# A change to a kernel

A Trainium2 kernel in raw Bass. Each change is traced through the code before it is run; then its result is given, and at the end why.

## The inputs

From the reference program:

~~~python
D_MODEL = 1024
BATCH = 1
SEQ = 512
DEPTH = 1
DEC_BATCH = 8
DEC_SEQ = 8
PAST_LEN = 256
PAGE_SIZE = 128
N_HEADS = 8
HEAD_DIM = 64
ATT_WIDTH = N_HEADS * HEAD_DIM
D_SSM = D_MODEL // 2
GROUP_CH = 16
N_GROUPS = D_SSM // GROUP_CH
SSM_STATE = 64
D_FF = 4 * D_MODEL
PLE_DIM = 256
Q_BLOCK = 128
RMS_EPS = 1e-6
DT_MIN = 1e-3
DT_MAX = 1e-1
SB_BIAS_INIT = -6.0
IN_WIDTH = 3 * ATT_WIDTH + D_SSM + 2 * D_MODEL
kernel_name = "hybrid_s5_stickbreaking_decoder_step"
~~~

The reference program's inputs, by name, type and shape:

~~~text
x_prompt: float32 [1, 512, 1024]
x_sample: float32 [8, 8, 1024]
p_prompt: float32 [1, 1, 512, 256]
p_sample: float32 [1, 8, 8, 256]
cache_k: float32 [1, 20, 128, 8, 64]
cache_v: float32 [1, 20, 128, 8, 64]
state_ssm: float32 [1, 8, 32, 64, 2]
page_table: int32 [8, 2]
g_mix: float32 [1, 1024]
w_in: float32 [1, 1024, 4096]
g_q: float32 [1, 64]
g_k: float32 [1, 64]
sb_bias: float32 [1, 8]
w_attn_out: float32 [1, 512, 1024]
ssm_a_re: float32 [1, 32, 64]
ssm_a_im: float32 [1, 32, 64]
ssm_log_dt: float32 [1, 32]
ssm_b_re: float32 [1, 32, 64, 16]
ssm_b_im: float32 [1, 32, 64, 16]
ssm_c_re: float32 [1, 32, 16, 64]
ssm_c_im: float32 [1, 32, 16, 64]
ssm_d: float32 [1, 512]
w_glu_val: float32 [1, 512, 1024]
w_glu_gate: float32 [1, 512, 1024]
w_out: float32 [1, 1024, 1024]
g_mlp: float32 [1, 1024]
w_up: float32 [1, 1024, 4096]
w_down: float32 [1, 4096, 1024]
g_ple: float32 [1, 1024]
w_ple: float32 [1, 256, 1024]
w_ple_gate: float32 [1, 1024, 1024]
~~~

## The kernel

This version passes the check below. Parts that the changes do not touch are left out, as marked.

~~~python
from contextlib import ExitStack
import numpy as np
import concourse.bass as bass
from concourse import mybir
ALU = mybir.AluOpType
ACT = mybir.ActivationFunctionType
F32 = mybir.dt.float32
F32R = mybir.dt.float32r
I32 = mybir.dt.int32
P = 128
D = 1024
KT = D // P
TP = 512
SB, ST = 8, 8
TS = SB * ST
T = TP + TS
HT = T // 2
H, HD = 8, 64
AW = H * HD
AT = AW // P
NPG, PG = 2, 128
DFF = 4096
PLE = 256
G, GC, NS = 32, 16, 64
GP = G // 2
CH = 8
NCH = T // CH
NPC = TP // CH
EPS = 1e-6
NPAGE, NVNEW = 10, 4
UW = 1024
NRAW, NSPLIT = 5, 3
TOK = [(128 * i, 128) for i in range(4)] + [(TP, TS)]
PI = float(np.pi)
# ... lines 35 to 37 left out
MAGIC = 12582912.0
ZOFF = {0: 0, 1: 512, 3: 896, 2: 1024}
ZW = 1280
SZW = 3 * 512
# ... lines 42 to 59 left out
DENSE = 4
LASTBANK = 6
def schedule_of(units):
    ev, jobs, uses = [], {}, [0] * 7
    n, dense = [0], [0]
    def job(name, place):
        jobs[name] = (place, uses[place])
        uses[place] += 1
    def dense_job(name):
        job(name, DENSE + dense[0] % 2)
        dense[0] += 1
    def event(*name, place=None):
        ev.append(name)
        if place is not None:
            job(name if len(name) > 1 else name[0], place)
    def unit(k=1):
        for _ in range(k):
            event("unit", n[0])
            for j in range(units[n[0]][3]):
                dense_job(("m", n[0], j))
            n[0] += 1
# ... lines 81 to 133 left out
    unit(4)
    for t in range(5):
        event("vout", t, place=t % 4)
    jobs["z_before"] = tuple(uses[:6])
    event("pairqk", 0)
    event("z", 0)
    event("z", 1)
    event("pairqk", 1)
    event("lsplit", 0)
    for h in range(H):
        if h % 2 == 0:
            event("pairv", h // 2)
        event("cum", h)
        if h < H - 1:
            event("lsplit", h + 1)
        event("wsplit", h)
        if h + 2 < H:
            event("z", h + 2)
            if h % 2 and h + 3 < H:
                event("pairqk", (h + 3) // 2)
        event("av", h, place=LASTBANK if h % 2 else 3)
    event("sz")
    for j in range(SB * NPG):
        event("skt", j)
        dense_job(("skt", j))
        if j == 7:
            unit()
    event("sl")
    unit(3)
    event("lsplit", H)
    event("scum")
    event("ysplit")
    unit()
    event("sav", place=3)
    event("merge")
# ... lines 169 to 209 left out
class Count:
    def __init__(self):
        self.made, self.waited, self.last = {}, {}, None
    def up(self, sem):
        self.made[sem] = self.made.get(sem, 0) + 1
        self.last = (sem, self.made[sem])
        return sem
    def upto(self, sem, count):
        self.last = (sem, count)
        return sem
    def next(self, sem):
        self.waited[sem] = self.waited.get(sem, 0) + 1
        return self.waited[sem]
def build(nc, i, o):
# ... lines 224 to 226 left out
    with ctx:
        def semaphore(name):
            return ctx.enter_context(nc.semaphore(name))
        def ring(name, slots):
            return [semaphore(f"{name}{slot}") for slot in range(slots)]
        ident_ready = semaphore("ident_ready")
        consts_ready = semaphore("consts_ready")
        gmix_in = semaphore("gmix_in")
        params_in = semaphore("params_in")
        sd_ready = semaphore("sd_ready")
        xn_ready = semaphore("xn_ready")
        h_hi = semaphore("h_hi")
        h_lo = semaphore("h_lo")
        w_hi = semaphore("w_hi")
        w_lo = semaphore("w_lo")
        act_hi = semaphore("act_hi")
        act_lo = semaphore("act_lo")
        sq_ready = semaphore("sq_ready")
        sq_used = semaphore("sq_used")
        nrm_ready = semaphore("nrm_ready")
        dt_ready = semaphore("dt_ready")
        theta_ready = semaphore("theta_ready")
        trig_ready = semaphore("trig_ready")
        s5_powers = semaphore("s5_powers")
        s5_bb = semaphore("s5_bb")
        ca_ready = semaphore("ca_ready")
        gnat_ready = semaphore("gnat_ready")
        vs_ready = semaphore("vs_ready")
        vs_spilled = semaphore("vs_spilled")
        t_in = semaphore("t_in")
        scanned = semaphore("scanned")
        fo_ready = semaphore("fo_ready")
        qk_hi = semaphore("qk_hi")
        qk_lo = semaphore("qk_lo")
        v_hi = semaphore("v_hi")
        v_lo = semaphore("v_lo")
        z_ready = semaphore("z_ready")
        z_abs = semaphore("z_abs")
        l_ready = semaphore("l_ready")
        L_raw = semaphore("L_raw")
        L_masked = semaphore("L_masked")
        L_hi = semaphore("L_hi")
        L_ready = semaphore("L_ready")
        cum_ready = semaphore("cum_ready")
        z_free = semaphore("z_free")
        w_masked = semaphore("w_masked")
        W_hi = semaphore("W_hi")
        w_ready = semaphore("w_ready")
        o_hi = semaphore("o_hi")
        table_in = semaphore("table_in")
        brow_in = semaphore("brow_in")
        qb_ready = semaphore("qb_ready")
        kt_used = semaphore("kt_used")
        vb_used = semaphore("vb_used")
        y_hi = semaphore("y_hi")
        y_lo = semaphore("y_lo")
        gl_sig = semaphore("gl_sig")
        mg_ready = semaphore("mg_ready")
        mg_hi = semaphore("mg_hi")
        mg_lo = semaphore("mg_lo")
        mg_done = semaphore("mg_done")
        xf_ready = semaphore("xf_ready")
        ms_sq = semaphore("ms_sq")
        ms_used = semaphore("ms_used")
        hs_ready = semaphore("hs_ready")
        hid_hi = semaphore("hid_hi")
        hid_lo = semaphore("hid_lo")
        pT_hi = semaphore("pT_hi")
        ysg_ready = semaphore("ysg_ready")
        yf_ready = semaphore("yf_ready")
        stored = semaphore("stored")
        act_steps = semaphore("act_steps")
        dve_steps = semaphore("dve_steps")
        pool_steps = semaphore("pool_steps")
# ... lines 301 to 311 left out
        def sb(name, shape, dt=F32):
            return ctx.enter_context(nc.sbuf_tensor(name, shape, dt))
# ... lines 314 to 323 left out
        bias = sb("bias", [P, H])
# ... lines 325 to 328 left out
        def placed(offset, name, shape, dt=F32):
            with ExitStack() as s:
                if offset:
                    s.enter_context(nc.sbuf_tensor(f"below_{name}", [P, offset // 4], F32))
                return s.enter_context(nc.sbuf_tensor(name, shape, dt))
        yact = placed(0, "yact", [P, AT, T])
        oT = [placed(9216 * (1 + n), f"oT{n}", [P, AT, T], F32R) for n in range(2)]
        qk = placed(27648, "qk", [P, 2, AT, T])
# ... lines 337 to 345 left out
        UT = placed(58880, "UT", [P, G, NCH])
# ... lines 347 to 349 left out
        CA = placed(77312, "CA", [P, 2, GP, CH + 1, GC])
        GT = placed(95744, "GT", [P, 2, GP, P])
        Tm = placed(95744, "Tm", [P, G, P])
        at = 112128
        def small(name, shape, dt=F32):
            nonlocal at
            t = placed(at, name, shape, dt)
            at += 4 * int(np.prod(shape[1:]))
            return t
# ... lines 359 to 381 left out
        khi, klo, qhi, qlo, vhi, vlo = pr
        Lsp, t1, t2 = [], [], []
# ... lines 384 to 392 left out
        pti = placed(122368, "pti", [1, SB * NPG], I32)
# ... lines 394 to 398 left out
        R = placed(0, "R", [P, KT, T])
# ... lines 400 to 413 left out
        banks = ctx.enter_context(nc.psum_tensor("banks", [P, 4, 512], F32))
        dense = ctx.enter_context(nc.psum_tensor("dense", [P, 2, 2, 512], F32))
        gates_d = nc.dram_tensor("gates_spill", [16, P, T], F32, kind="Internal").ap()
        vs_d = nc.dram_tensor("vs_spill", [GC, G, P], F32, kind="Internal").ap()
        def bank(job):
            if jobs[job][0] == LASTBANK:
                return dense[:, 1, 1, :]
            return banks[:, jobs[job][0], :]
        def dplace(job):
            return dense[:, jobs[job][0] - DENSE]
        def prod(job):
            return dplace(job)[:, :, 0:HT]
        def halves(ap):
            return ap.rearrange("p (a n) -> p a n", a=2)
        def f32(ap):
            return ap.bitcast(F32)
        def wsrc(u):
            kind, m, nk, nm = units[u]
            name, row, col = {
                "q": ("w_in", 0, 0), "k": ("w_in", 0, AW), "v": ("w_in", 0, 2 * AW), "u": ("w_in", 0, 3 * AW),
                "gate": ("w_in", 0, 4 * AW), "attn": ("w_attn_out", 0, 0), "val": ("w_glu_val", 0, 0),
                "glu": ("w_glu_gate", 0, 0), "out": ("w_out", 0, 0), "up": ("w_up", 0, 0),
                "down": ("w_down", 512 * (m // 8), 0), "ple": ("w_ple", 0, 0), "pgate": ("w_ple_gate", 0, 0)}[kind]
            col += 128 * (m % 8 if kind == "down" else m)
            w = i[name][0][row:row + 128 * nk, col:col + 128 * nm]
            return w.rearrange("(k p) m -> p k m", p=P)
        def wview(t, slot, u):
            return t[:, slot, :].rearrange("p (k m) -> p k m", k=units[u][2])
        def last_job(u):
            return ("m", u, units[u][3] - 1)
        FIRST = {}
        for n, u in enumerate(units):
            FIRST.setdefault(u[0], n)
        def full_of(job):
            return psum_full[jobs[job][0]]
        def free_of(job):
            return psum_free[jobs[job][0]]
        def full(job):
            return full_of(job), jobs[job][1] + 1
        def read(job):
            return free_of(job), jobs[job][1] + 1
        def used_before(job):
            return jobs[job][1] > 0
        def free(job):
            return free_of(job), jobs[job][1]
# ... lines 459 to 482 left out
            def weights(u):
                if u >= NRAW:
                    sync.wait_ge(w_lo, u - NRAW + 1)
                dst = wview(wraw, u % NRAW, u)
                sync.dma_start(dst, wsrc(u)).then_inc(raw_in[u % NRAW], 16)
            def tokens(t):
                t0, n = TOK[t]
                src = i["x_prompt"][0][t0:t0 + n, :] if t < 4 else i["x_sample"].rearrange("b s d -> (b s) d")
                sync.dma_start(xtok[0:n, t, :], src).then_inc(x_in[t], 16)
            def load_page(n):
                j, cache = n % (SB * NPG), i["cache_k" if n < SB * NPG else "cache_v"]
                page = sync.value_load(pti[0:1, j:j + 1], min_val=0, max_val=cache.shape[1] - 1)
                sync.dma_start(pages[:, n % NPAGE, :],
                               cache[0][bass.ds(page, 1)].rearrange("a r h d -> (a r) (h d)")).then_inc(page_in[n % NPAGE], 16)
# ... lines 497 to 514 left out
        N_PARAMS = 13 + 2 * 5
        @block.gpsimd
        def _(pool):
            count = Count()
            out_dmas = [0]
            def store(dst, src):
                pool.dma_start(dst, src).then_inc(stored, 16)
                out_dmas[0] += 1
            def tt(out, in0, in1, op):
                return nc.gpsimd.tensor_tensor(out=out, in0=in0, in1=in1, op=op)
# ... lines 525 to 557 left out
            def powers(lo, hi, n, part, step=1):
                v = pw_[:, part, lo:hi, :].rearrange("q k p -> q p k")
                if step < 0:
                    v = v[:, :, ::-1]
                return v.unsqueeze(3).to_broadcast([P, GP, n, GC])
            def gates_in(j):
                for slot in range(2):
                    pool.wait_ge(gate_out[slot], 16 * (j + 5))
                for which in range(2):
                    src = gates_d[8 * which + 2 * j:8 * which + 2 * j + 2].rearrange("m p t -> p m t")
                    pool.dma_start(gl[:, j % 2, which], src).then_inc(gl_in[j % 2], 16)
            def load_vnew(b):
                pool.dma_start(vnew[:, b % NVNEW, :], vtok[ST * b:ST * b + ST, 4, :]).then_inc(vnew_in[b % NVNEW], 16)
            def load_x2(t):
                t0, n = TOK[t]
                src = i["x_prompt"][0][t0:t0 + n, :] if t < 4 else i["x_sample"].rearrange("b s d -> (b s) d")
                pool.dma_start(xtok2[0:n, t % 2, :], src).then_inc(x2_in[t % 2], 16)
            def load_p(t):
                t0, n = TOK[t]
                src = i["p_prompt"][0, 0][t0:t0 + n, :] if t < 4 else i["p_sample"][0].rearrange("b s d -> (b s) d")
                pool.dma_start(ptok[0:n, t % 2, :], src).then_inc(p_in[t % 2], 16)
            for e in schedule:
                k, a = e[0], e[1:]
                if k == "s5big" and a[0] == 0:
# ... lines 582 to 588 left out
                    pool.wait_ge(*count.last)
                    tt(CA[:, 0], tm[0][:], tm[1][:], ALU.subtract).then_inc(count.up(pool_steps), 1)
                    pool.wait_ge(*count.last)
                    tt(tm[0][:], prr, ci, ALU.mult).then_inc(count.up(pool_steps), 1)
                    tt(tm[1][:], pri, cr, ALU.mult).then_inc(count.up(pool_steps), 1)
                    pool.wait_ge(*count.last)
                    tt(tm[0][:], tm[0][:], tm[1][:], ALU.add).then_inc(count.up(pool_steps), 1)
                    pool.wait_ge(*count.last)
                    nc.gpsimd.tensor_scalar(CA[:, 1], tm[0][:], -1.0, None, ALU.mult).then_inc(count.up(ca_ready), 1)
                    pool.wait_ge(*count.last)
                if k == "s5big":
# ... lines 600 to 612 left out
                    nc.gpsimd.tensor_tensor(out=gnat[:], in0=tm[0][:, :, 0:CH, :], in1=tm[1][:, :, 0:CH, :],
                                           op=ALU.subtract if part == 0 else ALU.add).then_inc(count.up(gnat_ready), 1)
                elif k == "vd":
                    pool.wait_ge(vs_ready, 1)
# ... lines 617 to 624 left out
                elif k == "tload":
                    for p in range(2):
                        for n in range(4):
                            pool.wait_ge(*full(("s", n, p)))
                    nc.gpsimd.memset(Tm[:], 0.0).then_inc(count.up(pool_steps), 1)
                    pool.wait_ge(*count.last)
                    pool.wait_ge(vs_spilled, 16)
                    for n in range(CH):
                        pool.dma_start(Tm[GC * n:GC * n + GC, :, GC * n:P],
                                      vs_d[:, :, 0:P - GC * n]).then_inc(t_in, 16)
                elif k == "pairqk" and a[0] == 0:
                    pool.dma_start(pti[:, :], i["page_table"].rearrange("b (n o) -> o (b n)", o=1)).then_inc(table_in, 16)
                elif k == "sfinal":
                    pool.wait_ge(*read("sfinal"))
                    store(o["ssm_sample"].rearrange("a b (p g) s i -> (a b p) (g s i)", g=2), sst[:, 0, :])
                    store(o["ssm_prompt"].rearrange("a b (p g) s i -> (a b p) (g s i)", g=2), sst[0:GP, 1, :])
                elif k == "vout":
                    t = a[0]
                    t0, n = TOK[t]
                    pool.wait_ge(*read(("vout", t)))
                    store(o["v_prompt"].rearrange("a b s h d -> (a b s) (h d)")[t0:t0 + n, :] if t < 4
                          else o["v_sample"].rearrange("a b s h d -> (a b s) (h d)"), vtok[0:n, t, :])
                elif k == "unit" and units[a[0]][0] == "gate":
                    m = units[a[0]][1]
                    pool.wait_ge(*read(("m", a[0], 0)))
                    pool.dma_start(gates_d[m], gst[:, m % 2, :]).then_inc(gate_out[m % 2], 16)
                elif k == "z":
                    pool.wait_ge(L_raw, a[0] + 1)
                    for b in range(4):
                        v = t2[a[0] % 2][:, ZOFF[b]:ZOFF[b] + P]
                        nc.gpsimd.affine_select(out=v, in_=v, compare_op=ALU.is_gt, fill=0.0, base=0,
                                                pattern=[[1, P]], channel_multiplier=-1).then_inc(count.up(L_masked), 1)
                elif k == "cum":
# ... lines 658 to 661 left out
                                                pattern=[[1, P]], channel_multiplier=-1).then_inc(count.up(w_masked), 1)
                elif k == "sz":
                    pool.dma_start(sbr[:, :], i["sb_bias"]).then_inc(brow_in, 16)
                    pool.wait_ge(*full(("av", H - 1)))
                    for b in range(NVNEW):
                        load_vnew(b)
                elif k == "sl":
                    pool.wait_ge(L_raw, H + 1)
                    v = t2[0][0:ST, 1024:SZW].rearrange("p (c t) -> p c t", t=ST)
                    nc.gpsimd.affine_select(out=v, in_=v, compare_op=ALU.is_gt, fill=0.0, base=0,
                                            pattern=[[0, 64], [1, ST]], channel_multiplier=-1).then_inc(count.up(L_masked), 1)
                elif k == "scum":
                    pool.wait_ge(z_free, H + 1)
# ... lines 675 to 712 left out
            pool.wait_ge(stored, 16 * out_dmas[0])
        def piece_list(h):
            return [(P, 0, ZW)] if h < H else [(P, 0, 1024), (ST, 1024, SZW)]
        def zflat(h, rows, c0, c1):
            if h % 2:
                return dense[0:rows, :, :, :].rearrange("p a b c -> p (a b c)")[:, c0:c1]
            return banks[0:rows, 0:3, :].rearrange("p b c -> p (b c)")[:, c0:c1]
        def sample_out(h2):
            v = bank("sav").rearrange("q (b p h t) -> q h p b t", b=SB, p=AT, h=2)
            return v[64 * h2:64 * h2 + 64, h2]
        def sample_cols(t, h2):
            return t[64 * h2:64 * h2 + 64, :, TP:T].rearrange("q p (b t) -> q p b t", t=ST)
        @block.scalar
        def _(scalar):
            count = Count()
            def split(u):
                if u >= len(units):
                    return
                scalar.wait_ge(raw_in[u % NRAW], 16 * (u // NRAW + 1))
                if u >= NSPLIT:
                    scalar.wait_ge(*full(last_job(u - NSPLIT)))
                nc.scalar.copy(whi[:, u % NSPLIT, :], wraw[:, u % NRAW, :]).then_inc(count.up(w_hi), 1)
            def feed(m, w):
                scalar.wait_ge(xf_ready, count.next(xf_ready))
                nc.scalar.copy(act[0][:, m, :], xf[:, m % 2, :]).then_inc(count.up(act_hi), 1)
                if m >= 2:
                    scalar.wait_ge(ms_used, (KT - 1) * (w - 1) + m - 1)
                elif w == 2:
                    scalar.wait_ge(*full(("ms", 0, "b")))
                nc.scalar.activation(sq[:, m % 2, :], R[:, m, :], ACT.Square).then_inc(count.up(ms_sq), 1)
# ... lines 743 to 799 left out
            for e in schedule:
# ... lines 801 to 822 left out
                elif k == "s5small":
# ... lines 824 to 829 left out
                    scalar.wait_ge(*count.last)
                    nc.scalar.activation(ta[3][:], ta[0][:], ACT.Sin, scale=-1.0, bias=halfpi[:, :]).then_inc(
                        count.up(trig_ready), 1)
                elif k == "unit":
                    unit_out(a[0])
                    split(a[0] + NSPLIT)
                elif k == "qkrstd":
                    for half in range(2):
                        scalar.wait_ge(*full(f"qs{half}"))
                        nc.scalar.activation(nrm[:, HT * half:HT * half + HT], banks[0:16, half, 0:HT], ACT.Sqrt,
                                                 scale=1.0 / HD, bias=eps[0:16, :]).then_inc(count.upto(*read(f"qs{half}")), 1)
                elif k in ("kout", "vout"):
                    t = a[0]
# ... lines 843 to 847 left out
                    dst = kst[0:n, t % 2, :] if k == "kout" else vtok[0:n, t, :]
                    nc.scalar.copy(dst, bank(e)[0:n, :]).then_inc(count.upto(*read(e)), 1)
                elif k == "ut":
                    q, half = a
# ... lines 852 to 870 left out
                elif k == "yt":
                    q, half = a
                    scalar.wait_ge(*full(e))
                    dst = yact[:, q, :].rearrange("p (n j) -> p j n", j=CH)[:, 4 * half:4 * half + 4, :]
                    nc.scalar.activation(dst, bank(e)[:, 0:4 * NCH].rearrange("p (j n) -> p j n", j=4),
                                             ACT.Gelu_apprx_tanh).then_inc(count.upto(*read(e)), 1)
                elif k == "pairqk":
                    p = a[0]
                    if p:
                        scalar.wait_ge(z_ready, 2 * p)
                    else:
                        scalar.wait_ge(*read(("vout", 3)))
                        scalar.wait_ge(*read(("vout", 4)))
                    nc.scalar.copy(khi[:], qk[:, 1, p, 0:TP]).then_inc(count.up(qk_hi), 1)
                    nc.scalar.copy(qhi[:], qk[:, 0, p, 0:TP]).then_inc(count.up(qk_hi), 1)
                elif k == "pairv":
                    p = a[0]
                    if p:
                        scalar.wait_ge(*full(("av", 2 * p - 1)))
                    nc.scalar.copy(vhi[:].rearrange("s (b c) -> s b c", b=4),
                                   vtok[:, 0:4, P * p:P * p + P]).then_inc(count.up(v_hi), 1)
                elif k in ("z", "sl"):
                    h = a[0] if k == "z" else H
                    t = t1[h % 2]
                    scalar.wait_ge(z_abs, h + 1)
                    for rows, c0, c1 in piece_list(h):
                        nc.scalar.activation(t[0:rows, c0:c1], t[0:rows, c0:c1], ACT.Exp).then_inc(
                            count.up(act_steps), 1)
                    scalar.wait_ge(*count.last)
                    for rows, c0, c1 in piece_list(h):
                        nc.scalar.activation(t[0:rows, c0:c1], t[0:rows, c0:c1], ACT.Ln, bias=1.0).then_inc(
                            count.up(l_ready if c1 > 1024 else act_steps), 1)
                elif k == "lsplit":
                    h = a[0]
                    scalar.wait_ge(L_masked, 4 * h + 4 if h < H else 4 * H + 1)
                    if h >= 2:
                        scalar.wait_ge(*full(("av", h - 2)))
                    for rows, c0, c1 in piece_list(h):
                        nc.scalar.copy(Lsp[h % 2][0][0:rows, c0:c1], t2[h % 2][0:rows, c0:c1]).then_inc(
                            count.up(L_hi if c1 > 1024 else act_steps), 1)
                elif k in ("cum", "scum"):
# ... lines 912 to 914 left out
                    for rows, c0, c1 in piece_list(h):
                        nc.scalar.activation(t1[h % 2][0:rows, c0:c1], zflat(h, rows, c0, c1), ACT.Exp, **kw).then_inc(
                            count.up(z_free if c1 > 1024 else act_steps), 1)
                elif k == "wsplit":
                    h = a[0]
                    scalar.wait_ge(w_masked, 4 * h + 4)
                    nc.scalar.copy(Lsp[h % 2][0][:, 0:ZW], t1[h % 2][:, 0:ZW]).then_inc(count.up(W_hi), 1)
                elif k == "av":
                    h = a[0]
                    r = 64 * (h % 2)
                    scalar.wait_ge(*full(e))
                    nc.scalar.copy(oT[0][r:r + 64, h // 2, 0:TP], bank(e)[r:r + 64, :]).then_inc(count.up(o_hi), 1)
                elif k == "skt":
                    j = a[0]
                    scalar.wait_ge(*full(e))
                    if j > 1:
                        scalar.wait_ge(kt_used, j - 1)
                    nc.scalar.copy(KTb[:, j % 2, :], dplace(e)[:, 0, :]).then_inc(count.upto(*read(e)), 1)
                elif k == "sav":
                    scalar.wait_ge(*full("sav"))
                    for h2 in range(2):
                        nc.scalar.copy(sample_cols(oT[0], h2), sample_out(h2)).then_inc(count.up(o_hi), 1)
                elif k == "ysplit":
                    nc.scalar.copy(yh[0][:], yact[:]).then_inc(count.up(y_hi), 1)
                elif k == "xT":
                    t, half = a
# ... lines 941 to 944 left out
                elif k == "msinv" and a[0] == 1:
                    for half, ab in enumerate("ab"):
                        scalar.wait_ge(*full(("ms", 1, ab)))
                        nc.scalar.activation(inv[:, HT * half:HT * half + HT], banks[:, half, 0:HT], ACT.Sqrt,
                                                 scale=1.0 / D, bias=eps[:, :]).then_inc(count.upto(*read(("ms", 1, ab))), 1)
                elif k == "pT":
                    t = a[0]
                    t0, n = TOK[t]
                    scalar.wait_ge(*full(e))
                    nc.scalar.copy(pT[0][:, :, t0:t0 + n], bank(e)[:, 0:2 * P].rearrange("p (k n) -> p k n", k=2)[:, :, 0:n]).then_inc(count.up(pT_hi), 1)
                elif k == "yout":
                    m = a[0]
                    scalar.wait_ge(*full(("yout", m, "a")))
                    nc.scalar.copy(ytok[:, 0:4, P * m:P * m + P], banks[:, 2, :].rearrange("p (t c) -> p t c", t=4)).then_inc(count.upto(*read(("yout", m, "a"))), 1)
                    scalar.wait_ge(*full(("yout", m, "b")))
                    nc.scalar.copy(ytok[0:TS, 4, P * m:P * m + P], banks[0:TS, 3, 0:P]).then_inc(count.upto(*read(("yout", m, "b"))), 1)
        @block.vector
        def _(vector):
            count = Count()
            def tt(out, in0, in1, op):
                return nc.vector.tensor_tensor(out=out, in0=in0, in1=in1, op=op)
            def cmul(out_re, out_im, a_re, a_im, b_re, b_im, s1, s2):
                tt(out=s1, in0=a_re, in1=b_re, op=ALU.mult).then_inc(count.up(dve_steps), 1)
                tt(out=s2, in0=a_im, in1=b_im, op=ALU.mult).then_inc(count.up(dve_steps), 1)
                vector.wait_ge(*count.last)
                tt(out=out_re, in0=s1, in1=s2, op=ALU.subtract).then_inc(count.up(dve_steps), 1)
                vector.wait_ge(*count.last)
                tt(out=s1, in0=a_re, in1=b_im, op=ALU.mult).then_inc(count.up(dve_steps), 1)
                tt(out=s2, in0=a_im, in1=b_re, op=ALU.mult).then_inc(count.up(dve_steps), 1)
                vector.wait_ge(*count.last)
                tt(out=out_im, in0=s1, in1=s2, op=ALU.add).then_inc(count.up(dve_steps), 1)
                vector.wait_ge(*count.last)
            def lower(lo, whole, hi):
                return nc.vector.tensor_tensor(out=lo, in0=whole, in1=f32(hi), op=ALU.subtract)
            def split(u):
                if u < len(units):
                    vector.wait_ge(w_hi, u + 1)
                    lower(wlo[:, u % NSPLIT, :], wraw[:, u % NRAW, :], whi[:, u % NSPLIT, :]).then_inc(
                        count.up(w_lo), 1)
            def feed(m, w):
                vector.wait_ge(*count.last)
                nc.vector.tensor_scalar(xf[:, m % 2, :], R[:, m, :], gains[:, w, m:m + 1], None, ALU.mult).then_inc(count.up(xf_ready), 1)
                vector.wait_ge(act_hi, KT * (w - 1) + m + 1)
                lower(act[1][:, m, :], xf[:, m % 2, :], act[0][:, m, :]).then_inc(count.up(act_lo), 1)
# ... lines 989 to 1054 left out
            for e in schedule:
# ... lines 1056 to 1168 left out
                elif k == "vd":
                    tt(dti[:], ident[0:GC, 0:GC].unsqueeze(1).to_broadcast([GC, G, GC]),
                       dd[:].unsqueeze(2).to_broadcast([GC, G, GC]), ALU.mult).then_inc(count.up(dve_steps), 1)
                    vector.wait_ge(*count.last)
                    tt(vs[:, :, 0:GC], vs[:, :, 0:GC], dti[:], ALU.add).then_inc(count.up(vs_ready), 1)
                elif k == "ug":
                    q, half = a
# ... lines 1176 to 1188 left out
                elif k == "scan":
# ... lines 1190 to 1198 left out
                    dst = Hb[:, :, :, 1 + d:NPC]
                    tt(dst, dst, sc[0][:, :, :, 0:n], ALU.add).then_inc(count.up(dve_steps), 1)
                    vector.wait_ge(*count.last)
                    tt(dst[:, 0], dst[:, 0], sc[1][:, 1, :, 0:n], ALU.subtract).then_inc(count.up(dve_steps), 1)
                    tt(dst[:, 1], dst[:, 1], sc[1][:, 0, :, 0:n], ALU.add).then_inc(count.up(scanned), 1)
                elif k == "sfinal":
                    vector.wait_ge(*count.last)
# ... lines 1206 to 1209 left out
                    vector.wait_ge(*count.last)
                    tt(Fh[:], Fh[:], t9[0][:], ALU.add).then_inc(count.up(dve_steps), 1)
                    vector.wait_ge(*count.last)
                    tt(Fh[:, 0], Fh[:, 0], t9[1][:, 1], ALU.subtract).then_inc(count.up(dve_steps), 1)
                    tt(Fh[:, 1], Fh[:, 1], t9[1][:, 0], ALU.add).then_inc(count.up(dve_steps), 1)
                    vector.wait_ge(*count.last)
                    nc.vector.tensor_copy(Fo[:].rearrange("q i (n p) -> q i p n", p=GP), Fh[:]).then_inc(count.up(fo_ready), 1)
                elif k == "pairqk":
                    p = a[0]
                    vector.wait_ge(qk_hi, 2 * p + 2)
                    lower(klo[:], qk[:, 1, p, 0:TP], khi[:]).then_inc(count.up(qk_lo), 1)
                    lower(qlo[:], qk[:, 0, p, 0:TP], qhi[:]).then_inc(count.up(qk_lo), 1)
                elif k == "pairv":
                    p = a[0]
                    vector.wait_ge(v_hi, p + 1)
                    vv = [x[:].rearrange("s (b c) -> s b c", b=4) for x in (vlo, vhi)]
                    lower(vv[0], vtok[:, 0:4, P * p:P * p + P], vv[1]).then_inc(count.up(v_lo), 1)
                elif k in ("z", "sl"):
                    h = a[0] if k == "z" else H
                    ta_, tb = t1[h % 2], t2[h % 2]
                    vector.wait_ge(*((z_ready, h + 1) if h < H else (kt_used, SB * NPG)))
                    if h >= 2:
                        vector.wait_ge(w_ready, h - 1)
                    for rows, c0, c1 in piece_list(h):
                        b = bias[0:rows, h:h + 1] if h < H else 0.0
                        nc.vector.tensor_scalar(tb[0:rows, c0:c1], zflat(h, rows, c0, c1), b, None,
                                                ALU.add).then_inc(count.up(dve_steps), 1)
                    vector.wait_ge(*count.last)
                    for rows, c0, c1 in piece_list(h):
                        z = tb[0:rows, c0:c1]
                        nc.vector.scalar_tensor_tensor(out=ta_[0:rows, c0:c1], in0=z, scalar=-1.0, in1=z,
                                                       op0=ALU.mult, op1=ALU.min).then_inc(
                            count.up(z_abs if c1 > 1024 else dve_steps), 1)
                    vector.wait_ge(l_ready, h + 1)
                    for rows, c0, c1 in piece_list(h):
                        nc.vector.scalar_tensor_tensor(out=tb[0:rows, c0:c1], in0=tb[0:rows, c0:c1], scalar=0.0,
                                                       in1=ta_[0:rows, c0:c1], op0=ALU.max, op1=ALU.add).then_inc(
                            count.up(L_raw if c1 > 1024 else dve_steps), 1)
                elif k == "lsplit":
                    h = a[0]
                    hi, lo = Lsp[h % 2]
                    vector.wait_ge(L_hi, h + 1)
                    for rows, c0, c1 in piece_list(h):
                        lower(lo[0:rows, c0:c1], t2[h % 2][0:rows, c0:c1], hi[0:rows, c0:c1]).then_inc(
                            count.up(L_ready if c1 > 1024 else dve_steps), 1)
                elif k == "wsplit":
                    h = a[0]
                    hi, lo = Lsp[h % 2]
                    vector.wait_ge(W_hi, h + 1)
                    lower(lo[:, 0:ZW], t1[h % 2][:, 0:ZW], hi[:, 0:ZW]).then_inc(count.up(w_ready), 1)
                elif k == "av":
                    h = a[0]
                    r = 64 * (h % 2)
                    if h == 0:
                        vector.wait_ge(stored, 16 * 7)
                    vector.wait_ge(o_hi, count.next(o_hi))
                    lower(oT[1][r:r + 64, h // 2, 0:TP], bank(e)[r:r + 64, :], oT[0][r:r + 64, h // 2, 0:TP]).then_inc(
                        count.upto(*read(e)), 1)
                elif k == "sz":
                    vector.wait_ge(brow_in, 16)
                    nc.vector.tensor_copy(brow[:].rearrange("o (b h t) -> o b h t", b=SB, h=H),
                                         sbr[:].unsqueeze(1).unsqueeze(3).to_broadcast([1, SB, H, ST])).then_inc(count.up(dve_steps), 1)
                    nc.vector.memset(Qb[:], 0.0).then_inc(count.up(dve_steps), 1)
                    vector.wait_ge(*count.last)
                    for h2 in range(2):
                        nc.vector.tensor_copy(Qb[64 * h2:64 * h2 + 64, :, :, 8 * h2:8 * h2 + 8],
                                             qk[64 * h2:64 * h2 + 64, 0, :, TP:T].rearrange("q p (b t) -> q b p t", t=ST)).then_inc(count.up(qb_ready), 1)
                elif k == "sav":
                    for h2 in range(2):
                        vector.wait_ge(o_hi, count.next(o_hi))
                        lower(sample_cols(oT[1], h2), sample_out(h2), sample_cols(oT[0], h2)).then_inc(
                            count.upto(*read("sav")) if h2 else count.up(dve_steps), 1)
                elif k == "ysplit":
                    vector.wait_ge(y_hi, count.next(y_hi))
                    lower(yh[1][:], yact[:], yh[0][:]).then_inc(count.up(y_lo), 1)
                elif k == "msinv":
                    w = a[0]
                    if w == 0:
                        for half, ab in enumerate("ab"):
                            vector.wait_ge(*full(("ms", 0, ab)))
                            nc.vector.tensor_scalar(inv[:, HT * half:HT * half + HT], banks[:, half, 0:HT], 1.0 / D, EPS,
                                                       ALU.mult, ALU.add).then_inc(count.upto(*read(("ms", 0, ab))), 1)
                        vector.wait_ge(*count.last)
                    else:
# ... lines 1294 to 1306 left out
            def mm(out, lhsT, rhs, start=False, stop=False):
                return nc.tensor.matmul(out, lhsT, rhs, start=start, stop=stop, skip_group_check=True)
            def three(out, w, x, start=False, stop=False):
                mm(out, w[0], x[0], start=start)
                mm(out, w[0], x[1])
                return mm(out, w[1], x[0], stop=stop)
# ... lines 1313 to 1325 left out
            def unit(u):
                kind, m0, nk, nm = units[u]
                tensor.wait_ge(w_lo, u + 1)
                x = operand(u)
                if u == 0:
                    tensor.wait_ge(h_lo, 10)
                if u == FIRST["attn"]:
                    tensor.wait_ge(*read("sav"))
                if u == FIRST["val"]:
                    tensor.wait_ge(y_lo, 1)
                if u == FIRST["ple"]:
                    tensor.wait_ge(*read(("pT", 4)))
                wh, wl = [wview(w, u % NSPLIT, u) for w in (whi, wlo)]
                for j in range(nm):
                    job = ("m", u, j)
                    if used_before(job):
                        tensor.wait_ge(*free(job))
                    out = dplace(job)
                    c = slice(P * j, P * j + P)
                    for k in range(nk):
                        if u == FIRST["out"]:
                            tensor.wait_ge(mg_lo, k + 1)
                        if u == FIRST["up"]:
                            tensor.wait_ge(act_lo, k + 1)
                        if u == FIRST["pgate"]:
                            tensor.wait_ge(act_lo, KT + k + 1)
                        if kind == "down" and j == 0 and m0 % 8 == 0:
                            tensor.wait_ge(hid_lo, 4 * (m0 // 8) + k + 1)
                        for w, xx, first, last in ((wh, x[0], k == 0, False), (wh, x[1], False, False),
                                                   (wl, x[0], False, k == nk - 1)):
                            for half in range(2):
                                ins = mm(out[:, half, 0:HT], w[:, k, c], xx[:, k, HT * half:HT * half + HT],
                                         start=first, stop=last)
                    ins.then_inc(full_of(job), 1)
            def transpose(out, in_, rows=P):
                return nc.tensor.transpose(out, in_, ident[0:rows, 0:rows])
            def page_scores(j):
                b, page = j // NPG, j % NPG
                tensor.wait_ge(*read(("skt", j)))
                for p in range(AT):
                    c = 16 * (AT * b + p)
                    ins = mm(banks[:, page, c:c + 16], KTb[:, j % 2, P * p:P * p + P], Qb[:, b, p, :], stop=True)
                ins.then_inc(kt_used, 1)
# ... lines 1369 to 1560 left out
                    tensor.wait_ge(*read(("av", H - 1)))
# ... lines 1562 to 1660 left out
INS = ["x_prompt", "x_sample", "p_prompt", "p_sample", "cache_k", "cache_v", "state_ssm", "page_table",
# ... lines 1662 to 1664 left out
OUTS = [("y_prompt", (1, TP, D)), ("y_sample", (SB, ST, D)), ("k_prompt", (1, 1, TP, H, HD)),
        ("v_prompt", (1, 1, TP, H, HD)), ("ssm_prompt", (1, 1, G, NS, 2)), ("k_sample", (1, SB, ST, H, HD)),
        ("v_sample", (1, SB, ST, H, HD)), ("ssm_sample", (1, SB, G, NS, 2))]
def kernel(**inputs):
# ... lines 1669 to 1672 left out
    for name in INS:
        a = np.ascontiguousarray(inputs[name])
        arrays[f"in_{name}"] = a
        i[name] = nc.dram_tensor(f"in_{name}", a.shape, mybir.dt.from_np(a.dtype), kind="ExternalInput").ap()
    for name, shape in OUTS:
        o[name] = nc.dram_tensor(f"out_{name}", shape, F32, kind="ExternalOutput").ap()
# ... lines 1679 to 1682 left out
~~~

## The check

Each version is built for the chip and then run in the instruction-level simulator with its race detector on. The run must end, and the outputs must be finite and agree with the reference within bounds. A version can fail by a data race, a semaphore race, a deadlock, NaN or inf, wrong values, a read of memory that it has not written, or a refusal by the build. The simulator fills memory that was never written with NaN and refuses most reads of bytes that still belong to an earlier tile.

## Change 1, to the kernel above

~~~diff
--- before.py
+++ after.py
@@ -137,21 +137,28 @@
     jobs["z_before"] = tuple(uses[:6])
     event("pairqk", 0)
     event("z", 0)
+    event("zln", 0)
     event("z", 1)
     event("pairqk", 1)
     event("lsplit", 0)
+    event("zln", 1)
     for h in range(H):
         if h % 2 == 0:
             event("pairv", h // 2)
         event("cum", h)
         if h < H - 1:
             event("lsplit", h + 1)
-        event("wsplit", h)
         if h + 2 < H:
             event("z", h + 2)
             if h % 2 and h + 3 < H:
                 event("pairqk", (h + 3) // 2)
+        event("wsplit", h)
+        if h:
+            event("oout", h - 1)
+        if h + 2 < H:
+            event("zln", h + 2)
         event("av", h, place=LASTBANK if h % 2 else 3)
+    event("oout", H - 1)
     event("sz")
     for j in range(SB * NPG):
         event("skt", j)
@@ -159,6 +166,7 @@
         if j == 7:
             unit()
     event("sl")
+    event("zln", H)
     unit(3)
     event("lsplit", H)
     event("scum")
@@ -632,8 +640,20 @@
                     for n in range(CH):
                         pool.dma_start(Tm[GC * n:GC * n + GC, :, GC * n:P],
                                       vs_d[:, :, 0:P - GC * n]).then_inc(t_in, 16)
-                elif k == "pairqk" and a[0] == 0:
-                    pool.dma_start(pti[:, :], i["page_table"].rearrange("b (n o) -> o (b n)", o=1)).then_inc(table_in, 16)
+                elif k == "pairqk":
+                    p = a[0]
+                    if p:
+                        pool.wait_ge(z_ready, 2 * p)
+                    else:
+                        pool.wait_ge(*read(("vout", 3)))
+                        pool.wait_ge(*read(("vout", 4)))
+                    nc.gpsimd.tensor_copy(khi[:], qk[:, 1, p, 0:TP]).then_inc(count.up(qk_hi), 1)
+                    nc.gpsimd.tensor_copy(qhi[:], qk[:, 0, p, 0:TP]).then_inc(count.up(qk_hi), 1)
+                    pool.wait_ge(*count.last)
+                    tt(klo[:], qk[:, 1, p, 0:TP], f32(khi[:]), ALU.subtract).then_inc(count.up(qk_lo), 1)
+                    tt(qlo[:], qk[:, 0, p, 0:TP], f32(qhi[:]), ALU.subtract).then_inc(count.up(qk_lo), 1)
+                    if p == 0:
+                        pool.dma_start(pti[:, :], i["page_table"].rearrange("b (n o) -> o (b n)", o=1)).then_inc(table_in, 16)
                 elif k == "sfinal":
                     pool.wait_ge(*read("sfinal"))
                     store(o["ssm_sample"].rearrange("a b (p g) s i -> (a b p) (g s i)", g=2), sst[:, 0, :])
@@ -648,7 +668,7 @@
                     m = units[a[0]][1]
                     pool.wait_ge(*read(("m", a[0], 0)))
                     pool.dma_start(gates_d[m], gst[:, m % 2, :]).then_inc(gate_out[m % 2], 16)
-                elif k == "z":
+                elif k == "zln" and a[0] < H:
                     pool.wait_ge(L_raw, a[0] + 1)
                     for b in range(4):
                         v = t2[a[0] % 2][:, ZOFF[b]:ZOFF[b] + P]
@@ -665,7 +685,7 @@
                     pool.wait_ge(*full(("av", H - 1)))
                     for b in range(NVNEW):
                         load_vnew(b)
-                elif k == "sl":
+                elif k == "zln":
                     pool.wait_ge(L_raw, H + 1)
                     v = t2[0][0:ST, 1024:SZW].rearrange("p (c t) -> p c t", t=ST)
                     nc.gpsimd.affine_select(out=v, in_=v, compare_op=ALU.is_gt, fill=0.0, base=0,
@@ -874,23 +894,16 @@
                     dst = yact[:, q, :].rearrange("p (n j) -> p j n", j=CH)[:, 4 * half:4 * half + 4, :]
                     nc.scalar.activation(dst, bank(e)[:, 0:4 * NCH].rearrange("p (j n) -> p j n", j=4),
                                              ACT.Gelu_apprx_tanh).then_inc(count.upto(*read(e)), 1)
-                elif k == "pairqk":
-                    p = a[0]
-                    if p:
-                        scalar.wait_ge(z_ready, 2 * p)
-                    else:
-                        scalar.wait_ge(*read(("vout", 3)))
-                        scalar.wait_ge(*read(("vout", 4)))
-                    nc.scalar.copy(khi[:], qk[:, 1, p, 0:TP]).then_inc(count.up(qk_hi), 1)
-                    nc.scalar.copy(qhi[:], qk[:, 0, p, 0:TP]).then_inc(count.up(qk_hi), 1)
+                elif k == "pairqk" and a[0] == 0:
+                    nc.scalar.preload_act_table_set("natural_log_exp_and_others")
                 elif k == "pairv":
                     p = a[0]
                     if p:
                         scalar.wait_ge(*full(("av", 2 * p - 1)))
                     nc.scalar.copy(vhi[:].rearrange("s (b c) -> s b c", b=4),
                                    vtok[:, 0:4, P * p:P * p + P]).then_inc(count.up(v_hi), 1)
-                elif k in ("z", "sl"):
-                    h = a[0] if k == "z" else H
+                elif k == "zln":
+                    h = a[0]
                     t = t1[h % 2]
                     scalar.wait_ge(z_abs, h + 1)
                     for rows, c0, c1 in piece_list(h):
@@ -919,11 +932,11 @@
                     h = a[0]
                     scalar.wait_ge(w_masked, 4 * h + 4)
                     nc.scalar.copy(Lsp[h % 2][0][:, 0:ZW], t1[h % 2][:, 0:ZW]).then_inc(count.up(W_hi), 1)
-                elif k == "av":
+                elif k == "oout":
                     h = a[0]
                     r = 64 * (h % 2)
-                    scalar.wait_ge(*full(e))
-                    nc.scalar.copy(oT[0][r:r + 64, h // 2, 0:TP], bank(e)[r:r + 64, :]).then_inc(count.up(o_hi), 1)
+                    scalar.wait_ge(*full(("av", h)))
+                    nc.scalar.copy(oT[0][r:r + 64, h // 2, 0:TP], bank(("av", h))[r:r + 64, :]).then_inc(count.up(o_hi), 1)
                 elif k == "skt":
                     j = a[0]
                     scalar.wait_ge(*full(e))
@@ -1214,11 +1227,6 @@
                     tt(Fh[:, 1], Fh[:, 1], t9[1][:, 0], ALU.add).then_inc(count.up(dve_steps), 1)
                     vector.wait_ge(*count.last)
                     nc.vector.tensor_copy(Fo[:].rearrange("q i (n p) -> q i p n", p=GP), Fh[:]).then_inc(count.up(fo_ready), 1)
-                elif k == "pairqk":
-                    p = a[0]
-                    vector.wait_ge(qk_hi, 2 * p + 2)
-                    lower(klo[:], qk[:, 1, p, 0:TP], khi[:]).then_inc(count.up(qk_lo), 1)
-                    lower(qlo[:], qk[:, 0, p, 0:TP], qhi[:]).then_inc(count.up(qk_lo), 1)
                 elif k == "pairv":
                     p = a[0]
                     vector.wait_ge(v_hi, p + 1)
@@ -1240,6 +1248,9 @@
                         nc.vector.scalar_tensor_tensor(out=ta_[0:rows, c0:c1], in0=z, scalar=-1.0, in1=z,
                                                        op0=ALU.mult, op1=ALU.min).then_inc(
                             count.up(z_abs if c1 > 1024 else dve_steps), 1)
+                elif k == "zln":
+                    h = a[0]
+                    ta_, tb = t1[h % 2], t2[h % 2]
                     vector.wait_ge(l_ready, h + 1)
                     for rows, c0, c1 in piece_list(h):
                         nc.vector.scalar_tensor_tensor(out=tb[0:rows, c0:c1], in0=tb[0:rows, c0:c1], scalar=0.0,
@@ -1257,14 +1268,14 @@
                     hi, lo = Lsp[h % 2]
                     vector.wait_ge(W_hi, h + 1)
                     lower(lo[:, 0:ZW], t1[h % 2][:, 0:ZW], hi[:, 0:ZW]).then_inc(count.up(w_ready), 1)
-                elif k == "av":
+                elif k == "oout":
                     h = a[0]
                     r = 64 * (h % 2)
                     if h == 0:
                         vector.wait_ge(stored, 16 * 7)
                     vector.wait_ge(o_hi, count.next(o_hi))
-                    lower(oT[1][r:r + 64, h // 2, 0:TP], bank(e)[r:r + 64, :], oT[0][r:r + 64, h // 2, 0:TP]).then_inc(
-                        count.upto(*read(e)), 1)
+                    lower(oT[1][r:r + 64, h // 2, 0:TP], bank(("av", h))[r:r + 64, :],
+                          oT[0][r:r + 64, h // 2, 0:TP]).then_inc(count.upto(*read(("av", h))), 1)
                 elif k == "sz":
                     vector.wait_ge(brow_in, 16)
                     nc.vector.tensor_copy(brow[:].rearrange("o (b h t) -> o b h t", b=SB, h=H),
~~~

### Trace

1. Hunks in order.
 - `schedule_of`: adds `zln` events, moves `wsplit` after `z`, and adds `oout`. After `sl` it adds `("zln", H)`.
 - Pool `pairqk`: takes over the khi/qhi/klo/qlo work with `qk_hi` and `qk_lo`. The `pti` load stays for p == 0.
 - Pool `z` becomes `zln` with a < H, and `sl` becomes the other `zln` (t2, `L_raw`, `L_masked`).
 - Scalar `pairqk`: the copies become a table preload. `z`/`sl` become `zln` (t1, `z_abs`, `l_ready`), and `av` becomes `oout` (oT[0], `o_hi`).
 - Vector: loses `pairqk`, `z`/`sl` is cut in two at `l_ready`, and `av` becomes `oout` (oT[1], the read semaphore of the av bank).

2. The new event order, unrolled.
 - Prologue: pairqk0, z0, zln0, z1, pairqk1, lsplit0, zln1.
 - h=0: pairv0, cum0, lsplit1, z2, wsplit0, zln2, av0.
 - h=1: cum1, lsplit2, z3, pairqk2, wsplit1, oout0, zln3, av1.
 - h=2: pairv1, cum2, lsplit3, z4, wsplit2, oout1, zln4, av2.
 - h=5: cum5, lsplit6, z7, wsplit5, oout4, zln7, av5. The test `h + 3 < H` is 8 < 8, so no pairqk comes here.
 - h=7: cum7, wsplit7, oout6, av7, then oout7.
 - The old h=0 was pairv0, cum0, lsplit1, wsplit0, z2, av0. So z(h+2) has moved ahead of wsplit(h).

3. Pool `pairqk`. For p=0 it waits for vout 3 and vout 4, the waits that scalar had. For p=1 it waits `z_ready` ≥ 2, so the z0 and z1 matmuls that read khi..qlo are finished before the overwrite. `tensor_copy` runs all SBUF to SBUF, which GpSimd may do. The two subtractions read `f32(khi[:])` and `f32(qhi[:])`. Could they read stale copies? `pool.wait_ge(*count.last)` names `qk_hi` at the second copy, value 2p+2. The first copy's +1 is needed to reach that value, so both are done. The wait closes it.

4. Can Pool's new place in the prologue lock? Its order is pairqk0, zln0 (`L_raw` ≥ 1), pairqk1 (`z_ready` ≥ 2), zln1 (`L_raw` ≥ 2). Vector's order is z0, zln0, z1, zln1 around lsplit0. zln0 on vector needs `l_ready` ≥ 1 from scalar zln0, which needs `z_abs` ≥ 1 from vector z0. z1 on vector needs `z_ready` ≥ 2 from the tensor engine, and z1 uses pair 0's operands, already made. No cycle shows; the tensor code for z is left out.

5. lsplit. Scalar lsplit0 waits `L_masked` ≥ 4, which Pool zln0 makes with four affine_selects. lsplit1 in trip h=0 waits for 8, from Pool zln1, which comes before. lsplit2 in trip h=1 waits for 12, from zln2 in trip h=0. Those counts agree with the events, given that zln2 is reached at all.

6. Vector z2 in trip h=0. The `z` branch keeps, untouched by the diff, these lines:
 `vector.wait_ge(*((z_ready, h + 1) if h < H else (kt_used, SB * NPG)))`
 `if h >= 2:` / `vector.wait_ge(w_ready, h - 1)`.
 For h=2 the second wait is `w_ready` ≥ 1. The only printed increment of `w_ready` is in vector's own `wsplit`: `lower(lo[:, 0:ZW], t1[h % 2][:, 0:ZW], hi[:, 0:ZW]).then_inc(count.up(w_ready), 1)`. It adds one per head.

7. Has any `w_ready` been made before z2 on vector? Events before z2 are pairqk0, z0, zln0, z1, pairqk1, lsplit0, zln1, pairv0, cum0 and lsplit1. Vector's lsplit raises `L_ready` (or `dve_steps`), zln raises `L_raw`, z raises `z_abs`, and pairv raises `v_lo`. None raises `w_ready`, so it stands at 0. wsplit0 is the very next event after z2 in the same `for e in schedule` loop on the same instruction stream.

8. Could the engine run wsplit0 ahead of the blocked wait? The Trainium skill's overview states that each engine has its own instruction stream and program counter, and its PSUM page describes the VectorE queue as strict FIFO. The wait on `w_ready` therefore stops everything behind it, including the only instruction that would raise `w_ready` to 1. Before the change, wsplit0 stood before z2, so the same wait was met by an earlier instruction of the same queue.

9. Is the wait merely stale, with another engine able to meet it? `w_ready` is created once as a semaphore, and the printed scalar and Pool lines use `W_hi` and `w_masked` instead. Some scalar, Pool and tensor lines are left out, so an unseen increment cannot be excluded by reading alone. The constant fits one increment per head, though: `h - 1` is 1 at z2, exactly wsplit0's count. The wait also has a purpose. z2 writes `t2[0]` and `t1[0]`, and wsplit0 reads `t1[0]` on scalar and on vector. Both use index 0 of the two-way `h % 2`, so z2 may not precede wsplit0's reads.

10. Spread of the stop. Scalar wsplit0 can raise `W_hi` to 1, but vector never reaches its `W_hi` wait. Scalar then meets zln2 and waits `z_abs` ≥ 3, which vector z2 would raise. Pool zln2 waits `L_raw` ≥ 3. The final stores wait never fills, so the run cannot end. On later trips the same shape repeats: z4 would need `w_ready` ≥ 3, from wsplit2 behind it.

11. Remaining places.
 - `oout`: the name `("av", h)` matches the job key, since `event("av", h, place=...)` has two names and keeps the tuple. oout0 in trip 1 precedes av2, which reuses bank 3, so `read(("av", 0))` would arrive in order. For oout7, the tensor wait on `read(("av", H - 1))` stands later.
 - av1 sits in bank 6. Odd z flats use columns 0 to 1279 of `dense`, that is, its banks 0 to 2, which leaves `dense[:, 1, 1, :]` free.
 - `preload_act_table_set("natural_log_exp_and_others")` names a set that the Trainium skill's ScalarE page lists as holding exp and ln. The builder's handling of the call is not shown.
 - The last zln, at H, waits `z_abs` ≥ 9 and `l_ready` ≥ 9, one per event, and is consistent.

12. Weighing. The cycle in steps 6 to 8 lies inside one in-order queue, with printed wait and printed increment, and holds on every schedule. It is met at z2, before any result of attention is formed. No race or legality fault showed in the printed lines before that point. The forecast is a hang: vector waits for `w_ready` ≥ 1 while wsplit0, which makes it, stands behind the wait.

Verdict before the run: it deadlocks (chance of passing: 4 in 100).

### Result

The version deadlocked.

~~~text
DeadlockException: Deadlock detected!
simulate(): machine quiescent with 25 timeline(s) still parked — deadlock:
  core 0 I-1417: parked on SemWait { wait: SyncWait { sync_type: semaphore, id: 132, ant_name: Some("z_abs"), wait_mode: sem_ge_imm, wait_value: Some(3), wait_reg: None }, receive_overhead_ns: 8 }
  core 0 I-141: parked on SemWait { wait: SyncWait { sync_type: semaphore, id: 209, ant_name: Some("psum_full6"), wait_mode: sem_ge_imm, wait_value: Some(4), wait_reg: None }, receive_overhead_ns: 0 }
  core 0 I-2682: parked on SemWait { wait: SyncWait { sync_type: semaphore, id: 142, ant_name: Some("w_ready"), wait_mode: sem_ge_imm, wait_value: Some(1), wait_reg: None }, receive_overhead_ns: 7 }
  core 0 I-5613: parked on SemWait { wait: SyncWait { sync_type: semaphore, id: 142, ant_name: Some("w_ready"), wait_mode: sem_ge_imm, wait_value: Some(1), wait_reg: None }, receive_overhead_ns: 12 }
[cut]
~~~

## Trying a fix

Steps 6 to 8 found it: I-2682 or I-5613, `w_ready` at 1, is vector z2, with wsplit0 behind it. `z_abs` at 3 is scalar zln2, as in step 10; `psum_full6` at 4 fits av7. The message is cut. Only the moved `wsplit` returns.

~~~diff
--- before.py
+++ after.py
@@ -149,9 +149,9 @@
         if h < H - 1:
             event("lsplit", h + 1)
+        event("wsplit", h)
         if h + 2 < H:
             event("z", h + 2)
             if h % 2 and h + 3 < H:
                 event("pairqk", (h + 3) // 2)
-        event("wsplit", h)
         if h:
             event("oout", h - 1)
~~~

Vector now meets wsplit(h) before z(h+2), so each `w_ready` ≥ h - 1 is met by an earlier instruction, and t1 is rewritten only after its last reader. The `zln`, `oout` and Pool `pairqk` changes stay. The remaining risk is a second fault hidden until now: Pool's first writes to khi to qlo rest on the vout waits alone, and what those bytes held before is left out. The printed counts agree, so passing is likelier. Chance of passing: 77 in 100.

The patched version passed the check.

The run confirms that restoring the order removes the deadlock; the patched version was not run on a chip. The patch cures the fault and undoes one line of the change: vector's `z` for h + 2 no longer precedes `wsplit` of h. Its first operation writes only t2, which `wsplit` does not read, so a later `w_ready` wait with the t1 write in `zln` could have kept that part of the move.

## Why change 1 failed

A wait needs an increment that does not stand behind it on the same in-order queue. That comes from the code's order and from the Trainium skill's strict FIFO for VectorE. Before the change, wsplit(h) preceded z(h+2) in the schedule, which met the wait and kept t1 whole for its last reader. By the same rule a chip would stop as well; not run.

The trace in hindsight. The forecast was right. Steps 6 to 8 decided it, and their counts hold. Step 10's wait of scalar's zln2 also agrees with the message. Step 9 left an unseen increment of `w_ready` open; the parked wait settles that none came. The tensor code for z in step 4 and the builder's handling of the table preload in step 11 rested on left-out matter. The patched version leaves both unaltered and passes, so in the simulator they hold.

To carry over. When events of a hand-written schedule are reordered, check each wait in a moved event, and in each event that it passes, against the place of the increment that meets it, above all where both stand on one in-order engine queue.
